# A change to a kernel

A Trainium2 kernel in raw Bass. Each change is traced through the code before it is run; then its result is given, and at the end why.

## The inputs

From the reference program:

~~~python
D_MODEL = 1024
BATCH = 1
SEQ = 512
DEPTH = 1
POOL_WIDTH = D_MODEL // 2
POOL_WINDOWS = (2, 4, 8, 16)
N_POOL_GROUPS = len(POOL_WINDOWS)
POOL_GROUP = POOL_WIDTH // N_POOL_GROUPS
N_HEADS = 8
HEAD_DIM = 64
ATTN_WIDTH = N_HEADS * HEAD_DIM
MOBA_BLOCK = 256
MOBA_TOPK = 3
Q_CHUNK = 32
D_FF = 4 * D_MODEL
N_BRANCHES = 2
IN_WIDTH = POOL_WIDTH + 3 * ATTN_WIDTH + N_BRANCHES * D_MODEL
EPS = 1e-6
NEG = -1e30
DEPTH_2 = 2
N_MIXERS = 2
N_DIFF_LAYERS = (DEPTH_2 + 1) // 2
N_SWA_LAYERS = DEPTH_2 // 2
DIFF_HEADS = 8
DIFF_HEAD_DIM = D_MODEL // DIFF_HEADS // 2
DIFF_Q_BLOCK = 128
SWA_Q_HEADS = 16
SWA_KV_HEADS = 4
SWA_GROUP = SWA_Q_HEADS // SWA_KV_HEADS
SWA_HEAD_DIM = D_MODEL // SWA_Q_HEADS
WINDOW = 128
SWA_BLOCK = WINDOW
ROPE_DIM = 64
ROPE_THETA = 10000.0
D_FF_2 = 2816
CONV_WIDTH = 3
PLE_DIM = 256
_drawn_inputs = setup_inputs
def setup_inputs(seed=0):
    out = dict(first_inputs(seed))
    for name, value in second_inputs(seed + 1).items():
        if name != "x":
            out[name + "_2"] = value
    return out
def setup_inputs(seed=0):
    import zlib
    import numpy as np
    out = dict(_drawn_inputs(seed))
    spreads = {}
    factors = {'norm_mix_pre': 3.202,
     'b_gate': 25.634,
     'pool_scale': 11.615,
     'norm_mix_post': 11.205,
     'norm_mlp_pre': 17.527,
     'norm_mlp_post': 13.638,
     'ple_norm_2': 52.101,
     'diff_lambda_2': 5.525,
     'diff_subln_2': 9.155,
     'swa_sinks_2': 29.904,
     'ffn_conv_b_2': 14.106,
     'attn_norm_2': 2.691,
     'ffn_norm_2': 5.331}
    for name, (base, spread) in spreads.items():
        noise = np.random.default_rng([zlib.crc32(name.encode()), seed]).standard_normal(out[name].shape)
        drawn = base * np.exp(spread * noise) if base else spread * noise
        out[name] = __import__('jax').numpy.asarray(drawn.astype(out[name].dtype))
    for name, factor in factors.items():
        out[name] = (out[name] * factor).astype(out[name].dtype)
    return out
~~~

## The kernel

This version passes the check below. Parts that the changes do not touch are left out, as marked.

~~~python
from contextlib import ExitStack
import numpy as np
import concourse.bass as bass
from concourse import mybir
F = mybir.dt.float32
R = mybir.dt.float32r
I32 = mybir.dt.int32
ACT = mybir.ActivationFunctionType
ALU = mybir.AluOpType
AX = mybir.AxisListType.X
S = 512
NC = 8
EPS = 1e-6
BIG = 3.0e38
NU = 6
LOOK = 4
NP = 3
# ... lines 18 to 36 left out
    def mark(self, key, by=1):
        self.n += by
        self.at[key] = self.n
        return self.sem, by
class Lane:
    def __init__(self, e):
        self.e, self.seen = e, {}
    def wait_ge(self, signal, key):
        value = 0 if isinstance(self.e, Count) else signal.at[key]
        if self.seen.get(signal.name, 0) < value:
            self.seen[signal.name] = value
            self.e.wait_ge(signal.sem, value)
class Count:
    def wait_ge(self, *a, **k):
        return self
# ... lines 52 to 54 left out
class Pool:
    def __init__(self, views):
        self.views, self.free = dict(enumerate(views)), [(i, ()) for i in range(len(views))]
    def get(self):
        assert self.free, "no buffer is free"
        i, events = self.free.pop(0)
        return i, self.views[i], tuple(events)
# ... lines 62 to 68 left out
    def take_back(self, first):
        gone = [x for x in self.free if x[0] >= first]
        self.free = [x for x in self.free if x[0] < first]
        assert len(gone) == len(self.views) - first
        for i, _ in gone:
            del self.views[i]
        return tuple(t for _, ts in gone for t in ts)
def program(nc, A, out):
    with ExitStack() as ctx:
        m = Machine(nc, ctx)
        units = Schedule(m, A, out, None).units
        table = Schedule(m, A, out, units).rows
# ... lines 81 to 92 left out
class Machine:
    def __init__(self, nc, ctx):
        def sb(name, shape, dt):
            return ctx.enter_context(nc.sbuf_tensor(name, shape, dt))
        self.ra = sb("ra", [128, 32, 2, S], R)
        self.h = sb("h", [128, NC, S], F)
        self.raw = sb("raw", [128, NP, 2, S], F)
        self.fa = sb("fa", [128, 8, S], F)
        self.tmp = sb("tmp", [128, NT, S], F)
        self.ssq = sb("ssq", [128, S], F)
        self.rb = sb("rb", [128, S], F)
        self.mask = sb("mask", [128, 642], F)
        self.rope = sb("rope", [128, 2, S], F)
        self.ident = sb("ident", [128, 128], F)
        self.ones = sb("ones", [128, 2], F)
        self.vec = sb("vec", [128, NV], F)
        self.sm = sb("sm", [128, 96], F)
        self.smi = sb("smi", [128, 4], I32)
        self.gbuf = sb("gbuf", [128, 4, S], F)
        self.cr = sb("cr", [128, S], F)[:, :]
        self.sr = sb("sr", [128, S], F)[:, :]
        self.banks = [ctx.enter_context(nc.psum_tensor(f"b{i}", [128, S], F)) for i in range(8)]
        self.parked = nc.dram_tensor("parked", (2, 128, NC, S), F, kind="Internal").ap()
# ... lines 116 to 119 left out
    def sig(self, name):
        return self.signals.setdefault(name, Signal(name))
    def hl(self, i):
        return self.ra[:, i, 0, :], self.ra[:, i, 1, :]
    def vc(self, name, i):
        return self.vec[:, V_COLS[name] + i:V_COLS[name] + i + 1]
STB = 7
# ... lines 127 to 133 left out
C2 = piece(TWO_PI - C1)
C3 = float(np.float32(TWO_PI - C1 - C2))
def sync_program(e, m, table):
    w = Lane(e)
    for n, (kind, a) in enumerate(table):
        if kind == "load":
            landed, dst, src, before = a
            for t in before:
# ... lines 142 to 151 stand in the diff
            e.dma_start(dst, src).then_inc(*parked.mark(n, 16))
        elif kind == "store":
            dst, src, scaled, stored = a
            w.wait_ge(*scaled)
            e.dma_start(dst, src).then_inc(*stored.mark(n, 16))
        elif kind == "stored":
            w.wait_ge(*a)
def gpsimd_program(e, m, table):
    w = Lane(e)
    w_high, w_low, low, els = (m.sig(k) for k in ("w_high", "w_low_p", "low_p", "elem_p"))
    for n, (kind, a) in enumerate(table):
        if kind == "constants":
            e.memset(m.ident[:, :], 0.0).then_inc(*els.mark((n, 0)))
            e.memset(m.ones[:, :], 1.0).then_inc(*els.mark((n, 1)))
# ... lines 166 to 173 stand in the diff
        elif kind == "rest" and a[4] == "p":
            dl, dh, src, rounded = a[:4]
            w.wait_ge(*rounded)
            e.tensor_tensor(dl, src, dh.bitcast(F), ALU.subtract).then_inc(*low.mark(n))
        elif kind == "sum_square" and a[3] == "p":
            q, squared, sum_ready = a[:3]
            w.wait_ge(*squared)
            w.wait_ge(*sum_ready)
            e.tensor_tensor(m.ssq[:, :], m.ssq[:, :], q, ALU.add).then_inc(*els.mark(n))
        elif kind == "rope" and a[6] == "p":
            sh, t1, sr = a[0], a[1], a[5]
            w.wait_ge(m.sig("rope_v"), (n, 0))
            w.wait_ge(*a[9])
            e.tensor_tensor(sh, sh, sr, ALU.mult).then_inc(*els.mark((n, 0)))
            w.wait_ge(m.sig("rope_v"), (n, 1))
            w.wait_ge(els, (n, 0))
            e.tensor_tensor(t1, t1, sh, ALU.add).then_inc(*els.mark(n))
        elif kind == "silu":
            z, y, conv = a
            w.wait_ge(m.sig("act"), n)
            e.tensor_tensor(y, y, z, ALU.mult).then_inc(*els.mark(n))
        elif kind == "normalize" and a[2] == "p":
            p, su, _, inverse = a
            w.wait_ge(*inverse)
            e.tensor_scalar(p, p, su, 1.0, ALU.mult, ALU.mult).then_inc(*els.mark(n))
def scalar_program(e, m, table):
    w = Lane(e)
    w_high, high, square, act, soft = (m.sig(k) for k in ("w_high", "high", "square", "act", "soft_a"))
    for n, (kind, a) in enumerate(table):
        if kind == "hold" and a[0] == "act":
            for t in a[1]:
                w.wait_ge(*t)
        elif kind == "warm":
# ... lines 207 to 213 stand in the diff
            e.activation(wh, src, ACT.Copy).then_inc(*w_high.mark(n))
        elif kind == "round":
            dst, src, made, free, scale = a
            for t in made + free:
                w.wait_ge(*t)
            if scale != 1.0:
                e.activation(src, src, ACT.Copy, scale=scale).then_inc(*high.mark((n, 0)))
                w.wait_ge(high, (n, 0))
# ... lines 222 to 238 left out
        elif kind == "copy_rb":
# ... lines 240 to 243 left out
            e.activation(m.rb[:, :], m.banks[STB][:, :], ACT.Copy).then_inc(*act.mark(n))
# ... lines 245 to 269 left out
        elif kind == "sigmoid":
            z, bias, made = a
            w.wait_ge(*made)
            if bias is None:
# ... lines 274 to 286 left out
        elif kind == "lambda":
            z, landed = a
            w.wait_ge(m.sig("stat_v"), (n, 1))
# ... lines 290 to 306 left out
def tensor_program(e, m, table):
    w = Lane(e)
    mm, score, turned, pv, stat = (m.sig(k) for k in ("mm", "score", "turned", "pv", "stat_t"))
    for n, (kind, a) in enumerate(table):
        if kind == "mm":
            (wh, wl), split_done, (xh, xl), x_ready, places, bank_free, start, stop = a
            for t in bank_free:
                w.wait_ge(*t)
            if split_done is not None:
# ... lines 316 to 318 left out
            for j, (b, c) in enumerate(places):
                ps = m.banks[b][:, :]
                e.matmul(ps, wh[:, c:c + 128], xh, start=start, stop=False)
                e.matmul(ps, wh[:, c:c + 128], xl, start=False, stop=False)
                last = e.matmul(ps, wl[:, c:c + 128], xh, start=False, stop=stop)
                if stop or j == len(places) - 1:
                    last.then_inc(*mm.mark((n, j)))
        elif kind == "hold" and a[0] == "pe":
            for t in a[1]:
                w.wait_ge(*t)
        elif kind == "score":
# ... lines 330 to 333 left out
            rr, qs, ks = slice(row, row + 64), slice(128 * i, 128 * i + 128), slice(lo, lo + nk)
# ... lines 335 to 337 left out
        elif kind == "turn":
# ... lines 339 to 341 left out
            for q in range(blocks):
                x = e.transpose(m.banks[b][:, 128 * q:128 * q + 128], src[:, 128 * q:128 * q + 128], m.ident[:, :])
            x.then_inc(*turned.mark(n))
        elif kind == "pv":
# ... lines 346 to 348 left out
            first = True
            for k, (_, kt, lo, hi) in enumerate(parts):
                vs = slice(128 * kt, 128 * kt + 128)
                ph, pl = (pt[z][:, kt, lo:hi] for z in range(2))
                dst = m.banks[b][:, 256 * pr + lo:256 * pr + hi]
                e.matmul(dst, vh[:, vs], ph, start=first, stop=False, skip_group_check=True)
                e.matmul(dst, vh[:, vs], pl, start=False, stop=False, skip_group_check=True)
                x = e.matmul(dst, vl[:, vs], ph, start=False, stop=k == len(parts) - 1, skip_group_check=True)
                first = False
            x.then_inc(*pv.mark(n))
        elif kind == "pv_halves":
# ... lines 360 to 362 left out
            for k, (_, kt, lo, hi) in enumerate(parts):
# ... lines 364 to 367 left out
            x.then_inc(*pv.mark(n))
        elif kind == "columns":
            parts, free = a[0], a[1]
            for t in free:
                w.wait_ge(*t)
            for k, (src, made) in enumerate(parts):
                w.wait_ge(*made)
                for i in range(4):
                    x = e.matmul(m.banks[STB][:, i:i + 1], src[:, 128 * i:128 * i + 128], m.ones[:, 0:1],
# ... lines 377 to 382 stand in the diff
            for t in free:
                w.wait_ge(*t)
            for q in range(4):
                x = e.matmul(m.banks[STB][:, 128 * q:128 * q + 128],
                             m.sm[:, col + q:col + q + 1].to_broadcast([128, 128]), m.ident[:, :],
                             start=True, stop=True)
            x.then_inc(*stat.mark(n))
        elif kind == "pool_mm":
# ... lines 391 to 394 left out
            e.matmul(ps, pwh[:, cs], gh, start=True, stop=False)
            e.matmul(ps, pwh[:, cs], gl, start=False, stop=False)
            e.matmul(ps, pwl[:, cs], gh, start=False, stop=True).then_inc(*mm.mark((n, 0)))
def vector_program(e, m, table):
    w = Lane(e)
    evac, low, soft, els, stat, rope = (m.sig(k) for k in ("evac", "low_v", "soft_v", "elem_v", "stat_v", "rope_v"))
    banks = m.banks
    for n, (kind, a) in enumerate(table):
# ... lines 403 to 408 stand in the diff
            e.tensor_tensor(dl, src, dh.bitcast(F), ALU.subtract).then_inc(*low.mark(n))
        elif kind == "input_low":
            (uh, ul), src, g, rounded, made, free = a
            w.wait_ge(*rounded)
            for t in made + free:
                w.wait_ge(*t)
            e.scalar_tensor_tensor(out=ul, in0=src, scalar=g, in1=uh.bitcast(F), op0=ALU.mult,
                                   op1=ALU.subtract).then_inc(*low.mark(n))
# ... lines 417 to 421 left out
        elif kind == "columns":
            D, col, sm_free, eps = a[2], a[3], a[4], a[5]
            x, y, s = banks[STB][:, 16:20], m.sm[:, col:col + 4], banks[STB][:, 32:36]
            w.wait_ge(m.sig("stat_t"), n)
            for t in sm_free:
                w.wait_ge(*t)
            if eps is None:
                e.tensor_scalar(x, banks[STB][:, 0:4], 1.0 / D, EPS, ALU.mult, ALU.add).then_inc(*stat.mark((n, 0)))
            else:
                w.wait_ge(*eps[1])
                e.scalar_tensor_tensor(out=x, in0=banks[STB][:, 0:4], scalar=1.0 / D, in1=eps[0], op0=ALU.mult,
# ... lines 433 to 439 left out
            for _ in range(3):
# ... lines 441 to 450 left out
        elif kind == "angles":
# ... lines 452 to 462 left out
            elif step == 4:
                x = e.tensor_scalar(n1, n1, MAGIC, None, ALU.subtract)
            elif step == 5:
                x = e.tensor_scalar(nh, n1, 2.0 ** -12, MAGIC, ALU.mult, ALU.add)
            elif step == 6:
                x = e.tensor_scalar(nh, nh, MAGIC, None, ALU.subtract)
# ... lines 469 to 482 left out
        elif kind == "sine":
            dst, r, reduced, which = a
            if which:
                w.wait_ge(m.sig("act"), n)
# ... lines 487 to 518 left out
        elif kind == "normalize" and a[2] == "v":
            p, su, _, inverse = a
# ... lines 521 to 536 left out
        elif kind in ("turn_low", "out_low"):
            dl, dh, src, rounded = a
            w.wait_ge(*rounded)
            e.tensor_tensor(dl, src, dh.bitcast(F), ALU.subtract).then_inc(*low.mark(n))
# ... lines 541 to 570 left out
        elif kind == "double":
# ... lines 572 to 575 left out
            e.tensor_tensor(dst[:, width:S], src[:, width:S], src[:, 0:S - width], ALU.add).then_inc(*els.mark((n, 0)))
            e.tensor_copy(dst[:, 0:width], src[:, 0:width]).then_inc(*els.mark(n))
        elif kind == "mean":
# ... lines 579 to 581 left out
            e.tensor_tensor(dst[:, 0:16], src[:, 0:16], m.vec[:, c:c + 16], ALU.mult).then_inc(*els.mark((n, 0)))
            w.wait_ge(els, (n, 0))
            e.tensor_tensor(dst[:, 0:16], dst[:, 0:16], x[:, 0:16], ALU.subtract).then_inc(*els.mark((n, 1)))
            e.scalar_tensor_tensor(out=dst[:, 16:S], in0=src[:, 16:S], scalar=1.0 / (2 << g), in1=x[:, 16:S],
                                   op0=ALU.mult, op1=ALU.subtract).then_inc(*els.mark(n))
# ... lines 587 to 602 left out
        elif kind == "residual_norm":
# ... lines 604 to 609 left out
            e.tensor_tensor(ps, y, banks[STB][:, :], ALU.mult).then_inc(*els.mark((n, 0)))
# ... lines 611 to 626 left out
        elif kind == "lambda":
            z, landed = a
            w.wait_ge(*landed)
# ... lines 630 to 635 left out
            w.wait_ge(m.sig("act"), n)
            e.tensor_tensor(m.lam, z[:, 387:388], z[:, 386:387], ALU.subtract).then_inc(*stat.mark((n, 2)))
# ... lines 638 to 640 left out
            e.tensor_scalar(m.sink8, m.vec[:, s:s + 16], 8.0, None, ALU.mult).then_inc(*stat.mark((n, 4)))
# ... lines 642 to 656 left out
        elif kind == "out_scale":
# ... lines 658 to 660 left out
            e.scalar_tensor_tensor(out=z, in0=z, scalar=m.subg, in1=banks[STB][:, :], op0=ALU.mult,
                                   op1=ALU.mult).then_inc(*els.mark(n))
        elif kind == "conv_two":
            y, z, left, right, one, times = a
            w.wait_ge(*one)
            e.scalar_tensor_tensor(out=y[:, 1:S], in0=z[:, 0:S - 1], scalar=left, in1=y[:, 1:S], op0=ALU.mult,
                                   op1=ALU.add).then_inc(*els.mark((n, 0)))
            w.wait_ge(els, (n, 0))
            e.scalar_tensor_tensor(out=y[:, 0:S - 1], in0=z[:, 1:S], scalar=right, in1=y[:, 0:S - 1], op0=ALU.mult,
                                   op1=ALU.add).then_inc(*els.mark((n, 1)))
            if times is not None:
# ... lines 672 to 682 left out
        elif kind == "final":
# ... lines 684 to 687 left out
            e.tensor_tensor(m.h[:, k, :], m.h[:, k, :], banks[STB][:, :], ALU.mult).then_inc(*els.mark(n))
def piece_time(n):
    return 0.16 + 0.53 * n / S
PSUM_READS = ("scaled_out", "scaled_q", "relu", "gated", "accumulate", "residual", "out_copy", "out_scale", "final",
              "out_low", "pool_scale")
def duration(kind, engine, a):
    if engine == "pe":
# ... lines 695 to 700 left out
        if kind in ("pv", "pv_halves"):
            return sum((3 if kind == "pv" else 2) * (0.109 if hi - lo == 128 else 0.12) for _, _, lo, hi in a[3])
        return 0.9
    if engine == "gp":
        return 0.6 if kind == "normalize" else 2.6 if kind == "rope" else 1.35
    if kind in ("row_max", "mask_min", "exp", "normalize", "turn_high", "turn_low", "combine"):
        n = a[1] if kind == "row_max" else a[0].shape[1] * (a[0].shape[2] if len(a[0].shape) == 3 else 1)
        n = S if kind in ("row_max", "combine") else n
# ... lines 709 to 711 left out
    if kind in ("reciprocal", "sum_ratio", "sink_column", "eps_sums"):
# ... lines 713 to 715 left out
    if kind in ("rope", "residual_norm", "fold_rope", "lambda"):
        return 1.5
    if kind == "conv_two":
        return 3.0 if a[5] is None else 3.7
# ... lines 720 to 722 left out
class Schedule:
    def __init__(self, m, A, out, units):
        self.m, self.plan, self.units, self.rows = m, units, [], []
        self.last = {}
        self.clock = dict(pe=0.0, ve=0.0, ac=0.0, gp=0.0)
        self.begun, self.ended = [], {}
        build(self, m, A, out)
    def row(self, kind, *args):
        self.rows.append((kind, args))
        self.begun.append(self.time_of(args))
        return len(self.rows) - 1
# ... lines 734 to 742 left out
    def done(self, engine, name, key):
        n = key[0] if isinstance(key, tuple) else key
        kind, args = self.rows[n]
        start = max(self.clock[engine], self.begun[n] + 0.06)
        took = duration(kind, engine, args)
        self.begun[n] = self.ended[(name, key)] = start + took
        self.clock[engine] = start + max(0.06, took - (0.0 if engine in ("pe", "gp") else 0.09))
        self.last[engine] = (self.m.sig(name), key)
        return self.last[engine]
    def now(self, engine):
        return (self.last[engine],) if engine in self.last else ()
class Flow:
    def __init__(self, sc):
        self.sc, self.products, self.waiting = sc, None, []
    def add(self, process):
        step = next(process, None)
        if step is not None:
# ... lines 760 to 763 left out
    def run(self, products):
        self.products = products
        sc, more = self.sc, True
        while self.waiting or more:
            ripe = []
            for entry in self.waiting:
                events = entry[2]()
                if events is not None:
                    ripe.append((sc.time_of(tuple(events)), entry))
            now = sc.clock["pe"]
# ... lines 774 to 790 left out
            self.resume(min(ripe, key=lambda x: x[0])[1])
def build(sc, m, A, out):
    h, fa, sm, banks, vec, hl, vc = m.h, m.fa, m.sm, m.banks, m.vec, m.hl, m.vc
    row, done, now, plan = sc.row, sc.done, sc.now, sc.plan
    rope, cr, sr = m.rope, m.cr, m.sr
    U_A = [hl(i) for i in range(8)]
    U_B = [hl(24 + i) for i in range(8)]
    U = list(U_A)
    WS = [hl(8 + i) for i in range(NU)]
    X0 = 8 + NU
    bank_free = [()] * 8
    st = dict(split=0, used=0)
    slot_split = [None] * NP
    unit_tok = {}
    unit_used = {}
    total = len(plan) * 2 if plan else 0
    landed_of = {}
    def put_weights(k):
# ... lines 809 to 821 stand in the diff
                put_weights(k + NP)
    def next_unit(name, idx):
        u = st["used"]
        st["used"] += 1
        if u % 2 == 0:
            sc.units.append((name, idx // 2))
        if plan is None:
            return u, WS[u % NU], None
        assert plan[u // 2] == (name, idx // 2), (plan[u // 2], name, idx)
        while st["split"] < min(total, u + 1 + min(LOOK, 1 + u)):
            put_split(st["split"])
            st["split"] += 1
        return u, WS[u % NU], unit_tok[u]
    flow = Flow(sc)
    launch = flow.add
# ... lines 837 to 840 left out
    def banks_of(lb, n):
        if None in [bank_free[b] for b in lb[:n]]:
            return None
        bs = [rot(lb) for _ in range(n)]
# ... lines 845 to 848 left out
    def multiply(unit, places, x, freed, start, stop, evac=None):
# ... lines 850 to 852 left out
        unit_used[u] = done("pe", "mm", (n, len(places) - 1))
        if stop:
            for j, (b, _) in enumerate(places):
                evac(j, b, (m.sig("mm"), (n, j)))
    def linear(name, G, K, rhs, ntiles, evac, lb, first=0):
        kk = 4 // G
        base = first * K // 4
        for g in range(ntiles // G):
            got = banks_of(lb, G)
            while got is None:
# ... lines 863 to 865 left out
            for ku in range(K // kk):
                unit = next_unit(name, base + g * (K // kk) + ku)
                for q in range(kk):
                    k = ku * kk + q
                    while rhs(k) is None:
                        yield "idle"
                    places = tuple((b, (q * G + j) * 128) for j, b in enumerate(bs))
                    multiply(unit, places, rhs(k), freed, k == 0, k == K - 1,
                             lambda j, b, t: evac(first + g * G + j, b, t))
                    freed = ()
                    yield
    def linear_pairs(name, rhs, ntiles, evac, lb):
        for j in range(ntiles):
# ... lines 879 to 881 left out
            while got is None:
# ... lines 883 to 885 left out
            for k in range(2):
                while rhs(k) is None:
                    yield "idle"
                multiply(unit, ((b, (2 * k + j % 2) * 128),), rhs(k), freed, k == 0, k == 1,
                         lambda _, b, t: evac(j, b, t))
# ... lines 891 to 894 left out
    def take_back(first):
        gone, n = [], len(T.views) - first
        while True:
            gone += [x for x in T.free if x[0] >= first]
            T.free = [x for x in T.free if x[0] < first]
# ... lines 900 to 902 left out
        for i, _ in gone:
            del T.views[i]
        return tuple(t for _, ts in gone for t in ts)
    def parts_of(dst, src, made, eng, free, tell, scale=1.0):
# ... lines 907 to 911 left out
        tell(done("ve", "low_v", n) if eng == "v" else done("gp", "low_p", n))
    stat = dict(sum_free=(), rb_use=(), cols={})
    def rstd_cols(parts, D, col, eps=None):
        n = row("columns", tuple(parts), bank_free[STB], D, col, stat["cols"].get(col, ()), eps)
        done("pe", "stat_t", n)
        bank_free[STB] = stat["cols"][col] = (done("ve", "stat_v", n),)
        return stat["cols"][col][0]
    def spread(col, rooted):
        n = row("spread", col, rooted, bank_free[STB])
        bank_free[STB] = None
        return done("pe", "stat_t", n)
    def norm(slots, sums=None, rank=-3, keep=False, two=False):
        return dict(slots=slots, tok=[None] * NC, n=0, sum=None, rb=None, spread=None, last=False, sums=sums, rank=rank, keep=keep, two=two)
    def rhs_of(x):
        return lambda k: (*x["slots"][k], x["tok"][k]) if x["tok"][k] else None
    def square(x, src, made, then=None):
        yield 0, "ac", lambda: (made,) if x["n"] == 0 or (x["sum"] and T.free) else None
        x["n"] += 1
        if x["n"] == 1:
            x["sum"] = done("ac", "square", row("square_first", src, (made,), stat["sum_free"]))
            x["left"] = NC - 1
# ... lines 933 to 935 left out
        i, q, free = T.get()
# ... lines 937 to 943 left out
        eng = "v" if x["left"] == 1 else x["sums"] or ("p" if sc.clock["gp"] + 0.5 < sc.clock["ve"] else "v")
        n = row("sum_square", q, s, x["sum"], eng)
        x["sum"] = done("ve", "elem_v", n) if eng == "v" else done("gp", "elem_p", n)
# ... lines 947 to 950 left out
    def root(x, more=None):
        made = (x["sum"], more[2]) if more else (x["sum"],)
        yield x["rank"], "pe", lambda: None if bank_free[STB] is None else (*made, *bank_free[STB])
# ... lines 954 to 957 left out
        yield -4 if x["rank"] == -2 else -3, "pe", lambda: None if bank_free[STB] is None else (v, *bank_free[STB])
# ... lines 959 to 966 left out
        bank_free[STB] = (x["rb"],)
    def scaled(x, b, tok, need=3):
        yield 0, "v", lambda: (tok, x["rb"]) if x["rb"] and len(T.free) >= need else None
        i, z, free = T.get()
        v = done("ve", "evac", row("scaled_out", z, b, x["rb"], free, tok))
        bank_free[b] = stat["rb_use"] = (v,)
        return i, z, v
    nin = [0]
    def load(dst, src, *before, after=None):
        sig = m.sig(f"in{nin[0]}")
        nin[0] += 1
# ... lines 978 to 997 stand in the diff
        yield 0, "ac", lambda: (*h_tok[k], *free)
        rounded = done("ac", "high", row("input_high", uh, h[:, k, :], g, h_tok[k], tuple(free)))
        yield 0, "v", lambda: (rounded,)
        n = row("input_low", (uh, ul), h[:, k, :], g, rounded, h_tok[k], tuple(free))
        x["tok"][k] = (done("ve", "low_v", n),)
    def input_of(x, k, gain, free):
        launch(make_u(x, k, (gain[0], gain[1] + k), free))
        launch(square(x, h[:, k, :], h_tok[k][0]))
    def input_in_bank(x, k, gain, free, b, made):
# ... lines 1007 to 1010 left out
        h_tok[k] = (done("ac", "act", row("copy_out", h[:, k, :], b, made, ())),)
        launch(square(x, h[:, k, :], h_tok[k][0]))
        yield 0, "v", lambda: h_tok[k]
        n = row("input_low", (uh, ul), ps, g, h_tok[k][0], (made,), free)
        x["tok"][k] = (done("ve", "low_v", n),)
        bank_free[b] = (x["tok"][k][0], h_tok[k][0])
    def residual_in_bank(b, j, made):
        return done("ve", "evac", row("residual", banks[b][:, :], banks[b][:, :], h[:, j, :], (made,), h_tok[j]))
    t_rope = []
    def rope_table(which, shift, add):
        yield 0, "v", lambda: () if len(T.free) > 6 else None
        (i0, ang, f0), (i1, n1, f1), (i2, nh, f2), (i3, r, f3) = (T.get() for _ in range(4))
        v = load(ang.bitcast(I32), A["pos"], *f0)
        before = (*f1, *f2, *f3)
# ... lines 1025 to 1041 left out
    def outputs(name, part, ready, scores_done, evac, early):
        def add(j, b, tok):
            h_tok[j] = bank_free[b] = (done("ve", "evac", row("residual", h[:, j, :], banks[b][:, :], h[:, j, :], (tok,),
                                                             h_tok[j])),)
# ... lines 1046 to 1059 left out
        yield from linear_pairs(name + "d", lambda k: part(6 + k) if ready(6 + k) else None, 8, evac,
                                [*LB7, STB])
    heads_used, scored = set(), set()
    def heads(n, VT, span, O, PTb, P_of, p_done, rank0, per):
# ... lines 1064 to 1078 left out
        def turns_of(t):
            for i in range(4):
                def need():
                    if (t, i) not in p_done or bank_free[tbk[0]] is None or (t and (t - 1, i // 2) not in used):
# ... lines 1083 to 1094 left out
        def products_of(t):
            for pr in range(2):
                def need():
                    if (t, 2 * pr) not in small or (t, 2 * pr + 1) not in small or VT(t) is None:
                        return None
                    if pr == 0 and bank_free[obk] is None:
# ... lines 1101 to 1125 left out
    def attention_pairs(npairs, Q, KT, VT, span, c0, sinks, mask_of, slope, O, PTb, norm_on):
# ... lines 1127 to 1130 left out
        def soft(t, i, b, score):
# ... lines 1132 to 1148 left out
            else:
                yield 0, "gp", lambda: (r,)
                p_done[(t, i)] = done("gp", "elem_p", row("normalize", p, su, norm_on, r))
        def scores(p):
            for i in range(4):
                def need():
                    if len(PB.free) < 2 or None in (bank_free[sbk[0]], bank_free[sbk[1]]):
                        return None
                    if Q(2 * p) is None or KT(2 * p) is None:
# ... lines 1158 to 1165 left out
                for t in (2 * p, 2 * p + 1):
                    k, buf, free = PB.get()
# ... lines 1168 to 1187 left out
    def attention_diff(n, Q, KT, VT, span, O, PTb):
# ... lines 1189 to 1192 left out
        def soft(t, i, bs, score):
# ... lines 1194 to 1197 left out
            for c, b in enumerate(bs):
                nm = sm[:, 24 + 4 * k + c:25 + 4 * k + c]
                v = done("ve", "soft_v", row("row_max", nm, b, score[c], ()))
                parts.append((b, (a, pb)[c], nm, su[c], v,
                              ((*x["free"], *sum1_free.get(t % 2, ())), x["pb_free"])[c]))
# ... lines 1203 to 1206 left out
            e = (m.sig("soft_a"), (r, 1))
            sum1_tok[t] = sum1_tok.get(t, ()) + (e,)
# ... lines 1209 to 1214 left out
        def scores(t):
            for i in range(4):
                def need():
                    if not PB.free or not T.free or None in (bank_free[sbk[0]], bank_free[sbk[1]]):
                        return None
                    if Q(t) is None or KT(t) is None:
# ... lines 1221 to 1224 left out
                k, a, free = PB.get()
                ti, pb, tfree = T.get()
                bs, score = [], []
                for c in range(2):
                    b = rot(sbk)
                    qh, ql, _, qt = Q(t)
                    kh, kl, _, kt_ = KT(t)
# ... lines 1232 to 1250 left out
    def v_tile(x, dst, key, gate, halves=True):
        def process(b, tok):
            i, z, v = yield from scaled(x, b, tok, 5)
            yield 0, "pe", lambda: (v, *bank_free[tbk[0]]) if gate() and bank_free[tbk[0]] is not None else None
# ... lines 1255 to 1266 left out
        return lambda _, b, tok: launch(process(b, tok))
# ... lines 1268 to 1272 left out
    def rope_tile(dst, key, scale=1.0, gate=always, free=lambda: now("pe"), eng="p", low="p"):
        def process(b, tok):
            yield 0, "v", lambda: (tok, t_cr[0]) if t_cr[0] and len(T.free) >= 5 else None
            i, sh, f1 = T.get()
            j, t1, f2 = T.get()
            n = row("rope", sh, t1, b, tok, cr, sr, eng, f1, f2, t_cr[0])
            bank_free[b] = (done("ve", "rope_v", (n, 1)),)
            g = done("ve", "rope_v", n) if eng == "v" else done("gp", "elem_p", n)
# ... lines 1281 to 1286 left out
        return lambda _, b, tok: launch(process(b, tok))
    o_tok = {}
    def parts_of_head(slot, t):
        return m.ra[:, slot, :, :].rearrange("p a b -> p (a b)")[:, 128 * (t % 2):]
    def halves_of(slot):
        x = m.ra[:, slot, :, :].rearrange("p a b -> p (a b)").rearrange("p (k z f) -> p z k f", z=2, f=64)
        return x[:, 0, :, :], x[:, 1, :, :]
    def O1(t, pv_done):
        j, r = t // 2, 64 * (t % 2)
        oh, ol = (z[r:r + 64, :] for z in hl(OO + j))
        src, other = banks[obk][r:r + 64, :], banks[obk][64 - r:128 - r, :]
# ... lines 1298 to 1308 left out
        o_tok[j] = o_tok.get(j, ()) + (lo,)
# ... lines 1310 to 1318 left out
    def small_consts():
        yield 0, "v", lambda: () if len(T.free) > 4 else None
        i, z, free = T.get()
        n = row("lambda", z, load(z[:, 0:256], A["lam"], *free))
# ... lines 1323 to 1325 left out
    def layer_input(l, k, free):
        yield 0, "ac", lambda: () if len(T.free) > 4 else None
        i, z, f = T.get()
        t_p = load(z, A["p"][l][:, k, :], *f)
# ... lines 1330 to 1333 left out
    def park(l):
        def f(j, b, tok):
            def process():
                yield 0, "ac", lambda: (tok,) if len(T.free) > 2 else None
                i, z, free = T.get()
                c = done("ac", "act", row("copy_out", z, b, tok, free))
                bank_free[b] = (c,)
                sig = m.sig(f"parked{l}{j}")
                n = row("park", m.parked[l][:, j, :], z, c, sig)
                sc.begun[n] += 3.0
                parked[(l, j)] = (sig, n)
                T.release(i, (sig, n))
            launch(process())
        return f
    def layer_projection(l, lb):
        rp = lambda k: (*hl(24 + k), pts[(l, k)]) if (l, k) in pts else None
        yield from linear_pairs(f"p_p{l}", rp, 8, park(l), lb)
    OO = X0 + 6
    def first_block():
# ... lines 1353 to 1364 stand in the diff
            def process(b, tok):
                gate = lambda: j < 2 or j - 2 in scored
                if gain is None:
                    i, z, v = yield from scaled(u, b, tok, 5)
                else:
                    yield 0, "v", lambda: (tok, u["rb"]) if u["rb"] and len(T.free) >= 5 else None
                    i, z, free = T.get()
                    v = done("ve", "evac", row("scaled_q", z, b, gain, u["rb"], free, tok))
                    bank_free[b] = stat["rb_use"] = (v,)
# ... lines 1374 to 1378 left out
            return lambda _, b, tok: launch(process(b, tok))
        def pool_in(g):
            def process(b, tok):
                i0, x, v = yield from scaled(u, b, tok, 5)
                yield 0, "v", lambda: (v,) if len(T.free) > 3 else None
                (i1, y1, f1), (i2, y2, f2) = T.get(), T.get()
# ... lines 1385 to 1396 left out
            return lambda _, b, tok: launch(process(b, tok))
# ... lines 1398 to 1412 left out
        for j in range(1, 4):
            gate = lambda j=j: j < 2 or 2 * j - 3 in heads_used
            for name, ev in (("w_q", qk_tile(j, 0, qs(j))), ("w_k", qk_tile(j, 1, None)),
                             ("w_v", v_tile(u, VV + j % 2, ("v", j), gate))):
                yield from linear(name, 1, 8, rhs_u, 1, ev, lb, first=j - 1)
# ... lines 1418 to 1422 left out
        def pool_weights():
            yield 0, "ac", lambda: () if len(T.free) > 2 and 7 in heads_used else None
            i, raw, free = T.get()
            t = load(raw, A["pool_w"], *free)
# ... lines 1427 to 1429 left out
            yield from parts_of(pw_parts, raw, (t,), "v", lambda: now("pe"), tell)
        pool_done = {}
        def pool_product(g):
            yield 0, "pe", lambda: (*pw_tok, *p_in[g], *bank_free[LB7[0]]) if (
                pw_tok and g in p_in and T.free and bank_free[LB7[0]] is not None) else None
            b = rot(LB7)
            n = row("pool_mm", pw_parts, slice(128 * g, 128 * g + 128), hl(PY + g), b, (*bank_free[b], *pw_tok, *p_in[g]))
            t = done("pe", "mm", (n, 0))
            bank_free[b] = None
            i, z, free = T.get()
# ... lines 1440 to 1480 left out
        rhs_o1 = lambda k: (*hl(OO + k), o_tok[k]) if len(o_tok.get(k, ())) == 2 else None
# ... lines 1482 to 1484 left out
        yield from linear("w_gp", 2, 8, rhs_u, 2, evac_g(0), LB2, first=0)
        yield from linear("w_ga", 2, 8, rhs_u, 2, evac_g(8), LB2, first=0)
# ... lines 1487 to 1489 left out
        for jj in range(4):
            if jj:
                yield from linear("w_gp", 2, 8, rhs_u, 2, evac_g(0), LB7, first=2 * jj)
                yield from linear("w_ga", 2, 8, rhs_u, 2, evac_g(8), LB7, first=2 * jj)
            if jj == 3:
                t_u_free = now("pe")
            yield from linear("w_bp", 2, 4, rhs_p, 2, evac_bp, LB7, first=2 * jj)
            yield from linear("w_ba", 2, 4, rhs_o1, 2, evac_ba, LB7, first=2 * jj)
        rhs_m = lambda k: (*hl(MM[k]), m_tok[k]) if k in m_tok else None
        def post_norm(gain, nxt, u_free, spare):
            yn = norm(None, rank=-2, keep=True, two=True)
            u = norm(U_A, rank=-2 if nxt[0] == "attn" else -3)
            def residual(k):
                yield 0, "v", lambda: (yn["rb"], y_tok[k], *bank_free[spare[0]]) if yn["rb"] and (
                    bank_free[spare[0]] is not None) and (k < 2 or u["tok"][k - 2]) else None
# ... lines 1505 to 1509 left out
                if k + 1 < NC:
                    launch(residual(k + 1))
                else:
                    bank_free[STB] = (v,)
# ... lines 1514 to 1531 left out
        def evac_up(blk):
            def f(j, b, tok):
                q = j - 4 * blk
                def process():
                    if blk == 0:
                        yield 0, "ac", lambda: (tok,) if len(T.free) > 1 else None
                        i, z, free = T.get()
# ... lines 1539 to 1543 left out
                    else:
                        yield 0, "v", lambda: (tok, u2["rb"]) if u2["rb"] and len(T.free) > 1 else None
                        i, z, free = T.get()
# ... lines 1547 to 1556 left out
        def evac_acc(first, last, yn):
            def f(j, b, tok):
                if first:
                    y_tok[j] = done("ac", "act", row("copy_out", y_chunk(j), b, tok, h_tok[j]))
# ... lines 1561 to 1569 left out
        for blk in range(NB + 1):
# ... lines 1571 to 1576 left out
            if blk < NB:
                yield from linear("w_up", 4, 8, rhs_u2, 4, evac_up(blk), LB7, first=4 * blk)
            if blk == NB:
                yn3, u3 = post_norm("mlp_post", ("attn", 0), now("pe"), [4, 5, 6])
            if blk >= 1:
                yield from linear("w_down", 1, 4, rhs_a(blk - 1), 8, lambda j, bk, t, b=blk: evac_acc(b == 1, b == NB, yn3)(
                    j - 8 * (b - 1), bk, t), LB7, first=8 * (blk - 1))
# ... lines 1584 to 1586 left out
    def residual_to(nxt, u, free):
        def f(j, b, tok):
            v = done("ve", "evac", row("residual", h[:, j, :], banks[b][:, :], h[:, j, :], (tok,), h_tok[j]))
            h_tok[j] = bank_free[b] = (v,)
# ... lines 1591 to 1596 left out
    def second_block_diff(u):
# ... lines 1598 to 1602 left out
        def O2(t, pv_done):
            yield 0, "ac", lambda: (pv_done,) if T.free else None
            i, z, f1 = T.get()
# ... lines 1606 to 1608 left out
            j, q, f2 = T.get()
# ... lines 1610 to 1613 left out
            yield -5, "pe", lambda: None if bank_free[STB] is None else (sq, *bank_free[STB])
            v = rstd_cols(((q, sq),), 128.0, 12, (sm[:, 64:68], eps))
            T.release(j, *now("pe"))
            yield -5, "pe", lambda: None if bank_free[STB] is None else (v, *bank_free[STB])
# ... lines 1618 to 1620 left out
            bank_free[STB] = (w,)
# ... lines 1622 to 1625 left out
        attention_diff(8,
# ... lines 1627 to 1629 left out
                       lambda i: (0, S), O2, PT2)
# ... lines 1631 to 1635 left out
        for t in range(1, 8):
# ... lines 1637 to 1639 left out
            for name, ev in (("d_q", rope_tile(base, ("q2", t), 0.125, gate)), ("d_k", rope_tile(base + 1, ("k2", t), 1.0, gate)),
                             ("d_v", v_tile(u, VV + t % 2, ("v2", t), vgate, False)))[1 if t == 1 else 0:]:
                yield from linear(name, 1, 8, rhs_u, 1, ev, lb, first=t - (2 if name == "d_q" else 1))
# ... lines 1643 to 1648 left out
    def ffn2(l, u, slots, nxt_gain):
# ... lines 1650 to 1652 left out
        T.lend([cr, sr], *now("ve"), *now("gp"))
        pl = {}
        def fetch():
            yield 0, "ac", lambda: heads_end
            for j in range(0, NC, 2):
                pl[j] = pl[j + 1] = load(fa[:, j:j + 2, :], m.parked[l][:, j:j + 2, :], *heads_end, parked[(l, j)],
# ... lines 1659 to 1699 left out
        def up(b):
            G, off = (4, 4 * b) if b < 5 else (2, 20)
            sfx, fst = ("", 4 * b) if b < 5 else ("t", 0)
            for val in (False, True):
                ev = evac_conv(b, val)
                yield from linear(f"f_{'gv'[val]}{l}{sfx}", G, 8, rhs_u, G, lambda j, bk, t: ev(j - fst + off, bk, t),
                                  LB7, first=fst)
# ... lines 1707 to 1829 left out
    def whole():
# ... lines 1831 to 1834 left out
        x, _ = yield from ffn2(1, u, None, None)
# ... lines 1836 to 1937 left out
~~~

## The check

Each version is built for the chip and then run in the instruction-level simulator with its race detector on. The run must end, and the outputs must be finite and agree with the reference within bounds. A version can fail by a data race, a semaphore race, a deadlock, NaN or inf, wrong values, a read of memory that it has not written, or a refusal by the build. The simulator fills memory that was never written with NaN and refuses most reads of bytes that still belong to an earlier tile.

## Change 1, to the kernel above

~~~diff
--- before.py
+++ after.py
@@ -142,10 +142,10 @@
                 w.wait_ge(*t)
             e.dma_start(dst, src).then_inc(*landed.mark(n, 16))
         elif kind == "weights":
-            slot, src, split_of_slot, landed = a
+            slot, units, src, split_of_slot, landed = a
             if split_of_slot is not None:
                 w.wait_ge(*split_of_slot)
-            e.dma_start(m.raw[:, slot, :, :].rearrange("p a b -> p (a b)"), src).then_inc(*landed.mark(n, 16))
+            e.dma_start(m.raw[:, slot, units, :].rearrange("p a b -> p (a b)"), src).then_inc(*landed.mark(n, 16))
         elif kind == "park":
             dst, src, copied, parked = a
             w.wait_ge(*copied)
@@ -166,8 +166,8 @@
             w.wait_ge(els, (n, 0))
             e.affine_select(out=m.ident[:, :], in_=m.ident[:, :], compare_op=ALU.not_equal, fill=1.0, base=0,
                             pattern=[[-1, 128]], channel_multiplier=1).then_inc(*els.mark(n))
-        elif kind == "split":
-            src, (wh, wl), landed, unit_used = a
+        elif kind == "split" and a[4] == "p":
+            src, (wh, wl), landed, unit_used, _ = a
             w.wait_ge(*landed)
             w.wait_ge(w_high, n)
             e.tensor_tensor(wl, src, wh.bitcast(F), ALU.subtract).then_inc(*w_low.mark(n))
@@ -207,7 +207,7 @@
             w.wait_ge(*a[0])
             e.activation(m.sm[:, 94:95], m.ones[:, 0:1], ACT.Copy).then_inc(*act.mark(n))
         elif kind == "split":
-            src, (wh, wl), landed, unit_used = a
+            src, (wh, wl), landed, unit_used, _ = a
             w.wait_ge(*landed)
             if unit_used is not None:
                 w.wait_ge(*unit_used)
@@ -377,6 +377,11 @@
                                  start=k == 0 and i == 0, stop=k == len(parts) - 1 and i == 3,
                                  skip_group_check=True)
             x.then_inc(*stat.mark(n))
+        elif kind == "busy":
+            b, count = a
+            for q in range(count):
+                x = e.matmul(m.banks[b][:, 0:128], m.ident[:, :], m.ident[:, :], start=True, stop=True)
+            x.then_inc(*stat.mark(n))
         elif kind == "spread":
             col, rooted, free = a
             w.wait_ge(*rooted)
@@ -403,6 +408,11 @@
         if kind == "hold" and a[0] == "dve":
             for t in a[1]:
                 w.wait_ge(*t)
+        elif kind == "split" and a[4] == "v":
+            src, (wh, wl), landed, unit_used, _ = a
+            w.wait_ge(*landed)
+            w.wait_ge(m.sig("w_high"), n)
+            e.tensor_tensor(wl, src, wh.bitcast(F), ALU.subtract).then_inc(*m.sig("w_low_v").mark(n))
         elif kind == "rest" and a[4] == "v":
             dl, dh, src, rounded = a[:4]
             w.wait_ge(*rounded)
@@ -809,13 +819,17 @@
         slot = k % NP
         name, i = plan[k]
         sig = m.sig(f"raw{slot}")
-        landed_of[k] = (sig, row("weights", slot, A[name][i], slot_split[slot], sig))
+        landed_of[2 * k] = landed_of[2 * k + 1] = (sig, row("weights", slot, slice(0, 2), A[name][i], slot_split[slot], sig))
+    def put_first_weights(z):
+        name, i = plan[0]
+        sig = m.sig("raw0")
+        landed_of[z] = (sig, row("weights", 0, slice(z, z + 1), A[name][i][:, S * z:S * z + S], None, sig))
     def put_split(u):
         k = u // 2
         slot = k % NP
-        n = row("split", m.raw[:, slot, u % 2, :], WS[u % NU], landed_of[k], unit_used.get(u - NU))
+        n = row("split", m.raw[:, slot, u % 2, :], WS[u % NU], landed_of[u], unit_used.get(u - NU), "p" if u else "v")
         done("ac", "w_high", n)
-        unit_tok[u] = done("gp", "w_low_p", n)
+        unit_tok[u] = done("gp", "w_low_p", n) if u else done("ve", "w_low_v", n)
         if u % 2:
             slot_split[slot] = unit_tok[u]
             if k + NP < len(plan):
@@ -978,20 +992,27 @@
         n = row("load", sig, dst, src, before)
         sc.begun[n] = max(sc.begun[n], sc.clock["pe"]) + 3.5 if after is None else after
         return (sig, n)
+    if plan:
+        put_first_weights(0)
     h_tok = [(load(h[:, 0, :], A["x"][:, 0, :], after=0.0),)]
-    t_vec = load(vec[:, :], A["vec"], after=0.0)
+    t_gain = load(vec[:, 0:NC], A["vec"][:, 0:NC], after=0.0)
     for i, (a, b) in enumerate(((1, 2), (2, 4), (4, 6), (6, 8))):
-        if plan and i < NP:
+        if plan and i == 0:
+            put_first_weights(1)
+        elif plan and i < NP:
             put_weights(i)
-        h_tok += [(load(h[:, a:b, :], A["x"][:, a:b, :], after=(1.0, 3.0, 6.0, 7.5)[i]),)] * (b - a)
+        h_tok += [(load(h[:, a:b, :], A["x"][:, a:b, :], after=(0.5, 3.0, 5.0, 6.5)[i]),)] * (b - a)
+    t_vec = load(vec[:, NC:], A["vec"][:, NC:], after=7.5)
     t_cst = load(m.mask[:, 0:S], A["alibi"])
     n = row("constants")
     row("warm", (m.sig("elem_p"), (n, 1)))
     t_id = done("gp", "elem_p", n)
     row("hold", "pe", (t_id,))
+    done("pe", "stat_t", row("busy", STB, 17))
+    sc.clock["pe"] = 0.0
     row("hold", "dve", (t_id,))
-    row("hold", "act", (t_vec,))
-    row("hold", "dve", (t_vec,))
+    row("hold", "act", (t_gain,))
+    row("hold", "dve", (t_gain,))
     def make_u(x, k, gain, free):
         uh, ul = x["slots"][k]
         g = vc(*gain)
@@ -1353,12 +1374,20 @@
         nonlocal OO
         QK, VV, OO, PY, PT1 = X0, X0 + 4, X0 + 6, X0 + 10, X0 + 14
         u = norm(U_A, "v", -2)
+        if plan:
+            put_split(0)
+            st["split"] = 1
         launch(make_u(u, 0, ("mix_pre", 0), ()))
         while u["tok"][0] is None:
             yield "idle"
         launch(square(u, h[:, 0, :], h_tok[0][0]))
         for k in range(1, NC):
             input_of(u, k, ("mix_pre", 0), ())
+        def vectors():
+            yield 0, "v", lambda: (t_vec,) if u["n"] == NC else None
+            row("hold", "dve", (t_vec,))
+            row("hold", "act", (t_vec,))
+        launch(vectors())
         rhs_u = rhs_of(u)
         p_in = {}
         def qk_tile(j, which, gain):
~~~

### Trace

1. Hunks in order.
- Sync "weights": gains `units`, writes `m.raw[:, slot, units, :]`, +16 on `raw{slot}`.
- Gpsimd "split": only when `a[4] == "p"`. Scalar "split": unpacks five.
- Tensor "busy": 17 matmuls into bank 7 columns 0:128, increments `stat_t`.
- Vector "split" for "v": reads raw and wh, writes wl, increments new `w_low_v`.
- `put_weights`: fills `landed_of[2k]` and `[2k+1]`. `put_first_weights(z)`: loads half z of raw slot 0, signal `raw0`.
- `put_split`: `landed_of[u]`; unit 0 goes to "v", others to "p".
- Prologue: two half loads, `vec` cut at NC = 8, busy row, holds on `t_gain`.
- `first_block`: split 0 is placed early; `vectors()` adds the holds on `t_vec`.

2. Shapes of the half loads. z=0: destination `m.raw[:, 0, 0:1, :]` is [128,1,512], rearranged to [128,512]; source `A[name][i][:, 0:512]`. z=1: columns 512:1024 into unit 1. Before the change, "p a b -> p (a b)" put columns 0:512 in unit 0, so the bytes go to the same places. F to F on the sync queue involves no cast. The units index matches `u % 2` in `put_split`.

3. Semaphore of the half loads. Rows in order: weights(z=0), load h[:,0], load vec[:,0:8], weights(z=1), load h[:,1:2], weights 1, and so on. Both weights rows take `sig = m.sig("raw0")` and pass None as split_of_slot. `mark(n, 16)` gives the first key value 16 and the second value 32. So `landed_of[0]` means raw0 >= 16 and `landed_of[1]` means raw0 >= 32.
Question: does anything keep the second DMA from incrementing before the first has landed? The sync program runs `if split_of_slot is not None: w.wait_ge(*split_of_slot)`; with None there is no wait. The h[:,0] and gain loads between them have empty `before`. Both halves are therefore issued back to back and in flight together.

4. Can the wait for 16 be met by the wrong increments? Each 128-partition copy uses k=16 engines, each posting +1 after its own data. The Trainium skill's DMA page says completion is not FIFO per issuing engine, and warns that two DMAs in flight on one semaphore let a wait pass early. Example: 15 engines finish half 0, one lags, and one engine posts for half 1: raw0 = 16. Taken by itself, scalar's `w.wait_ge(*landed)` for split 0 would then pass while part of `raw[:,0,0,:]` is unwritten, and `e.activation(wh, src, ACT.Copy)` would read it. Vector's `w.wait_ge(*landed)` on the same value, taken by itself, is equally exposed. A wait on 16 can be met by increments of different DMAs.

5. Was this shape present before? For slot 0, k=0 then k=3: row k=3 carries `slot_split[0]`, the low subtraction of unit 1, which had waited for raw0 >= 16. The first DMA had fully landed before the second was issued. Other loads each take a fresh `in{nin[0]}`. The first two rows are the new sharing. Unit 1's wait for 32 is sound by itself: both DMAs must finish, and weights 3 cannot add before it.

6. Reuse of slot 0. `put_split(1)` sets `slot_split[0] = unit_tok[1]`, a `w_low_p` event, then calls `put_weights(3)`, which rewrites both halves. Unit 0's low part is now read by Vector: `e.tensor_tensor(wl, src, wh.bitcast(F), ...)` incrementing `w_low_v`. Before, unit 0 and unit 1 both ran on gpsimd, each Q7 core taking its share in order. Now does w_low_p of unit 1 imply w_low_v of unit 0? Gpsimd split 1 waits on raw0 >= 32 and `w_high` of row 1. Scalar reaches row 1 after row 0's activation, with one input_high between, which waits on h and, as printed, not on Vector. So the DMA of weights 3 can overwrite `raw[:,0,0,:]` beside Vector's read. A second suspicion stands, a data race, unless left-out scalar lines happen to wait on a Vector event.

7. Timing of rows: `first_block` calls `put_split(0)` and sets split = 1. `next_unit` with u=0 runs the loop up to min(total, 0+1+min(4,1)) = 2, so put_split(1) runs once; u=1 reaches 1+1+2 = 4. `landed_of[2]`, `[3]` come from `put_weights(1)` and exist. No key is missing.

8. Consumers of unit 0: `unit_tok[0]` is the w_low_v event, handed through next_unit to the tensor row; its low part is covered. The w_high write precedes the low by `w.wait_ge(m.sig("w_high"), n)`. Operands are both SBUF, legal on Vector.

9. Busy row. Preceded by `row("hold", "pe", (t_id,))`, so ident is ready, including the affine_select. Bank 7 has no earlier user; columns 0:128 of fp32 fit 2 KiB. The next writer is a PE "columns" matmul with start at its first, in order on the same engine, and Vector waits on `stat_t` n before touching the bank. Its increment comes after all busy matmuls. It closes.

10. vec split. `hold` on `t_gain` covers columns 0:8. Readers of `vc("mix_pre", k)` need that name at column 0; `V_COLS` is left out. Readers of other columns need the `t_vec` holds, placed once `u["n"] == NC`. `scaled_q` needs `u["rb"]`, which follows all eight squares and the root; probable order, but the heap lines are left out. Undecided, with less weight.

11. Deadlock: split 0 on Vector precedes input_low there and waits only on raw0 and w_high; scalar's split 0 waits only on raw0. No cycle.

12. Weighing. The sharing of `raw0` by two unordered DMAs holds on every schedule and concerns Scalar's and Vector's waits for split 0. The overwrite of raw slot 0 beside Vector's read comes later, at the fourth weights DMA, and rests partly on hidden rows. Values might well come out right in a simulator run, but the race detector is on. The forecast is a semaphore race at the wait raw0 >= 16, with the data race as the runner-up.

Verdict before the run: it fails with a semaphore race (chance of passing: 6 in 100).

### Result

The version failed with a data race.

~~~text
RaceCondition: Single-core race (core 0)
WRITE(raw) without proper synchronization with prior op READ(raw) which is DVE instruction #1, but this WRITE is only synchronized with DVE instructions through #0. The current op is SDMA packets on HWDGE queue of SP (qSPDynamicHW) engines 0,1,2,3,4,5,6,7,8,9,10,11,12,13,14,15 (#12 on engine 0).
Prior Instruction I-17197 : DVE TensorTensor wait:S[w_high]>=1 out=[dt.float32r@ra_set+8704:[[32768, 128], [1, 512]]] in=[dt.float32@raw_set:[[3072, 128], [1, 512]], dt.float32@ra_set+8192:[[32768, 128], [1, 512]]] op=AluOpType.subtract  update:S[w_low_v]++1
Current Instruction I-65 :  SP DMACopy wait:S[w_low_p]>=1 out=[dt.float32@raw_set:[[3072, 128], [1, 1024]]] in=[dt.float32@in_w_first_set+393216:[[1024, 128], [1, 1024]]] queue=qSPDynamicHW mode=Copy oob_is_err=True cce_op=AluOpType.bypass single_packet=False ant_dge_precooked=True  update:S[raw0]+=16
~~~

## Trying a fix

Step 6 found it: DVE instruction #1 is unit 0's subtraction, signalled by `w_low_v`; the SP copy at +393216, weights 3, waits only `w_low_p` >= 1. That row must wait for both units' tokens. Steps 3 and 4's shared `raw0` is mended too, with a second signal.

~~~diff
--- before.py
+++ after.py
@@ -145,5 +145,6 @@
             slot, units, src, split_of_slot, landed = a
             if split_of_slot is not None:
-                w.wait_ge(*split_of_slot)
+                for t in split_of_slot:
+                    w.wait_ge(*t)
             e.dma_start(m.raw[:, slot, units, :].rearrange("p a b -> p (a b)"), src).then_inc(*landed.mark(n, 16))
         elif kind == "park":
@@ -820,8 +821,9 @@
         name, i = plan[k]
         sig = m.sig(f"raw{slot}")
-        landed_of[2 * k] = landed_of[2 * k + 1] = (sig, row("weights", slot, slice(0, 2), A[name][i], slot_split[slot], sig))
+        before = (slot_split[slot], unit_tok[2 * (k - NP)]) if slot_split[slot] is not None else None
+        landed_of[2 * k] = landed_of[2 * k + 1] = (sig, row("weights", slot, slice(0, 2), A[name][i], before, sig))
     def put_first_weights(z):
         name, i = plan[0]
-        sig = m.sig("raw0")
+        sig = m.sig(("raw0", "raw0_second")[z])
         landed_of[z] = (sig, row("weights", 0, slice(z, z + 1), A[name][i][:, S * z:S * z + S], None, sig))
     def put_split(u):
~~~

Weights 3 now waits for unit 1 on gpsimd and unit 0 on Vector, so no reader of raw slot 0 remains. Its `raw0` increments also follow both waits for 16, and each half has its own count. Later rows elide the older `w_low_p` wait. Remaining risks are one more semaphore, the left-out `time_of` meeting a pair of events, which `load` already gives it, and a `vec` reader ahead of the `t_vec` holds. Passing is more likely than not. Chance of passing: 77 in 100.

The patched version passed the check.

The pass confirms that the pair wait removes the reported overwrite; the patched version was not run on a chip. The patch cures the fault. Weights 3 can no longer be issued beside Vector's read; for later slots the added event brings no wait, since `Lane` skips a count already seen. The half loads stay in flight together. `raw0_second` was not tested alone, so its need is unproven by the runs. That `time_of` takes a pair of events rested on left-out lines, and the build bore it out.

## Why change 1 failed

The rule comes from the code and the message: an overwrite must follow every reader, and a count on one semaphore says nothing of a reader on another engine that signals another unless a chain of waits links the two. Before the change, units 0 and 1 both incremented `w_low_p`, so unit 1's event was the count 2 and covered both reads. The Trainium skill's architecture page calls unsynchronised access to the same memory a real hazard, so a chip could subtract from new weights if Vector lagged; not run there.

The trace in hindsight. Step 12 went wrong in its ranking. It put the `raw0` sharing first and the overwrite second, as resting "partly on hidden rows". Step 6 had already named the reported pair, yet never counted `w_low_p`: 2 before the change, 1 after. That count, with `w.wait_ge(*split_of_slot)` as the DMA's only wait, settles the matter unless a hidden row happens to wait on Vector. Step 12 also miscounted: after the two half loads and weights 1 and 2, weights 3 is the fifth weights DMA, not the fourth.

Step 4's early pass at `raw0` 16 leaves out the holds on `t_gain`: that load follows the first half on the same queue and 16 engines, and Scalar and Vector wait for it before split 0. The second half's increments are ordered neither after that wait nor, across engines, after the increments it counts, but the first half has landed by then. The mistake was to infer that the checker would report it: the message does not mention it, and no run kept the sharing with the overwrite mended. The Trainium skill's DMA page has each engine's increment land after its earlier writes, and in the patched version `("raw0", "raw0_second")[z]` gives each half its own semaphore besides.

To carry over. When one of several readers of a reused buffer moves to another engine and semaphore, recount what the single stored "free" event covers, and check that the next overwrite is ordered after every reader, by its own wait or through a chain of waits.
